# A change to a kernel

A Trainium2 kernel in raw Bass. Each change is traced through the code before it is run; then its result is given, and at the end why.

## The inputs

From the reference program:

~~~python
D_MODEL = 1024
BATCH = 1
SEQ = 256
DEPTH = 2
HEAD_DIM = 64
NSA_HEADS = 8
NSA_KV_GROUPS = 2
NSA_HPG = NSA_HEADS // NSA_KV_GROUPS
MOBA_HEADS = 8
CMP_STRIDE = 16
CMP_LEN = 2 * CMP_STRIDE
CMP_HIDDEN = 128
SEL_BLOCK = 64
SEL_TOPK = 16
WINDOW = 512
MOBA_BLOCK = 256
MOBA_TOPK = 3
Q_CHUNK = 128
ROPE_THETA = 10000.0
D_FF = -(-8 * D_MODEL // (3 * 256)) * 256
NEG = -1e30
FORCE_SCORE = 1e4
NSA_QW = NSA_HEADS * HEAD_DIM
NSA_KVW = NSA_KV_GROUPS * HEAD_DIM
NSA_GATEW = NSA_HEADS * 3
MOBA_W = MOBA_HEADS * HEAD_DIM
BRANCH_GATEW = 2 * D_MODEL
IN_SPLITS = (NSA_QW, NSA_KVW, NSA_KVW, NSA_KVW, NSA_KVW, NSA_KVW, NSA_KVW, NSA_GATEW, MOBA_W, MOBA_W, MOBA_W, BRANCH_GATEW)
IN_COLS = NSA_QW + 6 * NSA_KVW + NSA_GATEW + 3 * MOBA_W + BRANCH_GATEW
CHUNK = 64
Q_BLOCK = 128
MEM_LEN = 256
NORM_EPS = 1e-6
D_FF_2 = 2816
DIFF_HEADS = 4
DIFF_HEAD_DIM = 64
DIFF_V_DIM = 2 * DIFF_HEAD_DIM
SB_HEADS = 8
SB_HEAD_DIM = 64
A_QK_WIDTH = 2 * DIFF_HEADS * DIFF_HEAD_DIM
def setup_inputs(seed=0):
    out = dict(first_inputs(seed))
    for name, value in second_inputs(seed + 1).items():
        if name != "x":
            out[name + "_2"] = value
    return out
def setup_inputs(seed=0):
    import zlib
    import numpy as np
    out = dict(_drawn_inputs(seed))
    spreads = {}
    factors = {'norm_mix': 8.0,
     'norm_ffn': 5.013,
     'nsa_q_gain': 8.0,
     'nsa_k_gain': 8.0,
     'nsa_cmp_pe': 3.975,
     'moba_q_gain': 8.0,
     'moba_k_gain': 8.0,
     'ffn_norm_2': 3.946,
     'mix_norm_2': 3.044,
     'diff_q_norm_2': 7.067,
     'diff_k_norm_2': 7.668,
     'diff_subln_2': 7.844,
     'mla_q_norm_2': 8.0,
     'mla_kv_norm_2': 8.0,
     'mla_qk_norm_q_2': 8.0,
     'mla_qk_norm_k_2': 8.0,
     'xm_norm_2': 8.0,
     'xm_mem_norm_2': 8.0,
     'xm_q_norm_2': 8.0,
     'xm_k_norm_2': 8.0}
    for name, (base, spread) in spreads.items():
        noise = np.random.default_rng([zlib.crc32(name.encode()), seed]).standard_normal(out[name].shape)
        drawn = base * np.exp(spread * noise) if base else spread * noise
        out[name] = __import__('jax').numpy.asarray(drawn.astype(out[name].dtype))
    for name, factor in factors.items():
        out[name] = (out[name] * factor).astype(out[name].dtype)
    return out
~~~

## The kernel

This version passes the check below. Parts that the changes do not touch are left out, as marked.

~~~python
from contextlib import ExitStack
import numpy as np
import concourse.bass as bass
from concourse import mybir
ALU = mybir.AluOpType
ACT = mybir.ActivationFunctionType
AX = mybir.AxisListType
F32 = mybir.dt.float32
F32R = mybir.dt.float32r
I32 = mybir.dt.int32
BF16 = mybir.dt.bfloat16
P = 128
D, S, L = 1024, 256, 2
DC = D // P
TT = S // P
# ... lines 16 to 20 left out
NCMP = S // CMP - 1
# ... lines 22 to 25 left out
MH, MQ, MR, MV = 16, 96, 32, 64
# ... lines 27 to 35 left out
    ("mix", 1): [(1, 6), (1, 7), (1, 8), (1, 9)],
    ("ffn", 1): [(1, 10), (1, 11)],
}
# ... lines 39 to 44 stand in the diff
LAMBDA_INIT = 0.8 - 0.6
CONSTS = (("ident", 128), ("ones", 128), ("tri", 128), ("causal", 384), ("chunked", 384),
          ("strict", 384), ("cmp_add", 32), ("cmp_mul", 32), ("diag", 8), ("cos", 64),
# ... lines 48 to 57 left out
    out, at = {}, 0
# ... lines 59 to 65 left out
class Tally:
# ... lines 67 to 69 left out
    def sig(self, name, *keys, by=1):
        n = self.count[name] = self.count.get(name, 0) + by
        for key in keys:
            assert key not in self.marks, key
            self.marks[key] = (name, n)
        self.last[name.split("_")[0]] = (name, n)
        return self.sems(name), by
    def at(self, key):
        if self.known is None:
            return self.sems("dve_step"), 1
        name, n = self.known[0][key]
        return self.sems(name), n
# ... lines 82 to 84 left out
    def bank(self, key):
        return 0 if self.known is None else self.known[1][key]
def weight_panels(w):
# ... lines 88 to 90 left out
    def group(name, g, a, c0, c1, deep=4):
        v = rows(a)
        depths = deep if isinstance(deep, tuple) else (deep,) * (v.shape[1] // deep)
        assert sum(depths) == v.shape[1]
        for n, depth in enumerate(depths):
            c = sum(depths[0:n])
            out.append(((name, g, n), "split", [(0, v[:, c:c + depth, c0:c1])]))
# ... lines 98 to 145 left out
    for l in range(L):
# ... lines 147 to 153 left out
            wide(("wout", 2), w["ab_w_out_2"][0], 512)
            wide(("xq", 0), w["xm_w_q_2"][0], 512)
            wide(("xkv", 1), w["xm_w_kv_2"][1], 512)
# ... lines 157 to 165 stand in the diff
        half_ffn(1)
    return out
def build(nc, w, known):
# ... lines 169 to 171 left out
    split_no = {key: n for n, key in enumerate(split_keys)}
    panel_no = {key: n for n, (key, _, _) in enumerate(panels)}
    with ExitStack() as ctx:
# ... lines 175 to 181 left out
        tally = Tally(sems, known)
        sig, at, own = tally.sig, tally.at, tally.own
# ... lines 184 to 191 left out
        sq = sb("sq", [P, 2, 512])
        rot = sb("rot", [P, 2, 512])
        tabs = sb("tabs", [P, 5, 2, TT, HD])
# ... lines 195 to 207 left out
        scol = sb("scol", [P, DC])
        gcol = sb("gcol", [P, DC])
# ... lines 210 to 213 left out
        gates = sb("gates", [P, TT, 24])
        wt = sb("wt", [P, TT, 32])
        lam = sb("lam", [P, 4])
# ... lines 217 to 222 stand in the diff
        def overlay(*tensors):
            with ExitStack() as stack:
                return [stack.enter_context(nc.sbuf_tensor(*t)) for t in tensors]
        _, hid_hl = overlay(("gap1", [P, 6144], F32), ("hid_hl", [P, 2, FC, S], F32R))
        _, lat_hl, _, mem_hl = overlay(("gap2", [P, 6144], F32), ("lat_hl", [P, 2, 6, S], F32R),
                                       ("gap3", [P, 5120], F32),
                                       ("mem_hl", [P, 2, DC, S], F32R))
        (y_mix,) = overlay(("y_mix", [P, 2, YL], F32R))
        _, y_ab = overlay(("gap4", [P, 6144], F32), ("y_ab", [P, 2, DC, S], F32R))
# ... lines 232 to 235 left out
        tok = sb("tok", [P, 6144])
        feat = sb("feat", [P, 8192])
        aux = sb("aux", [P, 4096])
        psum = ctx.enter_context(nc.psum_tensor("psum", [P, 8, 512], F32))
# ... lines 240 to 249 left out
        def raw(key, chunks, width):
# ... lines 251 to 262 left out
            def until(self, key, ahead=0, **how):
                last = n = panel_no[key]
                while ahead and n + 1 < len(panels) and panels[n + 1][1] != "raw":
                    n += 1
                    if panels[n][1] == "split":
                        last = n
                        ahead -= 1
                while self.next <= last:
                    name, kind, _ = panels[self.next]
                    if kind == "split":
                        self.one(name, **how)
                    elif kind == "ada" and self.ada is not None:
                        self.ada(name)
                    self.next += 1
# ... lines 277 to 310 left out
        tok_mq, tok_mk = group_of(tok[:, 2048:3584]), group_of(tok[:, 3584:5120])
        mla_t = feat[:, 4096:8192].rearrange("p (b a h s) -> p b a h s", b=2, a=2, s=S)
# ... lines 313 to 373 left out
        def loop_heads(*stages):
            out = []
            for st in stages:
                heads, mask, scale = attention_of(st)
# ... lines 378 to 414 left out
        before = dict(SEQ)
        after = {prev: st for st, prev in SEQ}
        after[prev] = None
# ... lines 418 to 421 left out
        def _(sp):
# ... lines 423 to 438 left out
            sp.wait_ge(sems("out_written"), tally.count["out_written"])
# ... lines 440 to 484 left out
        def _(act):
            def run(out, in_, func, name, *keys, **kw):
                act.activation(out, in_, func, **kw).then_inc(*sig(name, *keys))
# ... lines 488 to 599 left out
            def rsqrts(squared):
                for k, n, width in squared:
                    act.wait_ge(*at(("sq read", k)))
                    rsqrt(rs[:, k % 2, 0:n], ss[:, k % 2, 0:n], width, "act_rs", ("rs", k))
            def copies(job, dst, scale=None):
                act.wait_ge(*at(("full", job)))
                shape = dst.shape
                src = psum[0:shape[0], tally.bank(job), :]
                n = 1
                for d in shape[1:]:
                    n *= d
                src = src[:, 0:n]
                if len(shape) == 3:
                    src = src.rearrange("p (a b) -> p a b", b=shape[2])
                kw = {} if scale is None else {"scale": scale}
                run(dst, src, ACT.Copy, "act_copied", ("copied", job), ("free", job), **kw)
# ... lines 616 to 671 left out
            def first_block(l):
# ... lines 673 to 712 left out
                for i in range(HEADS + LAG + 1):
# ... lines 714 to 721 left out
                    if i == 0:
# ... lines 723 to 726 left out
                        act.wait_ge(*at(("sq read", k - 2)))
# ... lines 728 to 732 left out
                    if i == 1:
                        k = kc_square
                        act.wait_ge(*at(("sq read", k)))
# ... lines 736 to 763 left out
            def ffn(f):
# ... lines 765 to 774 left out
                for i in range(FC):
# ... lines 776 to 783 left out
                    if i >= 2:
                        act.wait_ge(*at(("product", f, i - 2)))
# ... lines 786 to 790 left out
            def diff_mixer():
# ... lines 792 to 796 left out
                def abin_out(i):
                    squared = []
                    if i < 3:
                        splits.until(("abin", i, 1), 2)
                    act.wait_ge(*at(("column done", st)))
# ... lines 802 to 821 left out
                def beside():
                    for i in (3, 4, 5):
                        for n in range(2):
                            for k in range(4):
                                if k == 3 and n == 0:
                                    splits.until(("abin", i, 0), 2)
                                if k == 3 and n == 1:
                                    abin_out(i)
                                yield
# ... lines 831 to 884 left out
            def mla_mixer():
# ... lines 886 to 889 left out
                def latents(name, job, chunks):
                    act.wait_ge(*at(("full", job)))
                    for c in chunks:
                        b = psum[:, tally.bank(job), S * (c % 2):S * (c % 2) + S]
                        run(lat_hl[:, 0, c, :], b, ACT.Copy, "act_hi", ("h hi", name, c),
                            scale=lat_gain(c))
                        run(squares[:, c, :], b, ACT.Square, "act_squares", ("squares", name, c))
                for q in range(2):
# ... lines 898 to 926 stand in the diff
                        b = psum[:, tally.bank(job), :].rearrange("p (h n) -> p h n", n=P)
                        act.wait_ge(*at(("full", job)))
                        run(tok_mk[:, i % 2, t, :, 0:HD], b[:, :, 0:HD], ACT.Copy,
                            "act_tok", ("tok", job), scale=scale)
                        k = n_sq[0]
                        n_sq[0] += 1
                        act.wait_ge(*at(("sq read", k - 2)))
                        run(sq[:, k % 2, 0:4 * HD].rearrange("p (h n) -> p h n", n=HD),
                            b[:, :, 0:HD], ACT.Square, "act_sq", ("sq", k), scale=scale)
# ... lines 936 to 971 stand in the diff
            def cross(l):
                st = ("cross", l)
# ... lines 974 to 976 left out
                squared = []
                act.wait_ge(*at(("column done", st)))
                for t in range(TT):
                    squared += evacuate(((("xq", l), 0), t), [(0, 512, q_x[:, t, :])],
                                        [(0, 4, P, "xq")], rcol[:, 0, t:t + 1])
# ... lines 982 to 1017 left out
        def _(pe):
            holder, opened = {}, {}
            whole = {st for st, _ in SEQ}
            def open_bank(key, pool=ROTATING):
                bank = min(pool, key=lambda b: opened.get(b, -1))
                if bank in holder:
                    pe.wait_ge(*at(("free", holder[bank])))
                holder[bank], opened[bank] = key, len(tally.banks)
                tally.banks[key] = bank
                return psum[:, bank, :]
# ... lines 1028 to 1039 left out
            def stats(st, sq_t, chunks, first=0, b=None):
                b = open_bank(("stats", st)) if b is None else b
                for c in range(first, chunks):
                    pe.wait_ge(*at(("squares", st, c)))
                    mm = pe.matmul(b[:, 0:S], ones, sq_t[:, c, :], start=c == 0,
                                   stop=c == DC - 1 or c == chunks - 1, skip_group_check=True)
                mm.then_inc(*sig("pe_stats", *([] if chunks < DC and first == 0 and st in whole
                                               else [("full", ("stats", st))])))
                return b
            def product(out, wt_hl, act_hl, start, stop, weights_still=True):
                for n, (a, b) in enumerate(((0, 0), (0, 1), (1, 0)) if weights_still else
                                           ((0, 0), (1, 0), (0, 1))):
                    left, right = ((wt_hl[a], act_hl[b]) if weights_still else
                                   (act_hl[b], wt_hl[a]))
                    mm = pe.matmul(out, left, right, start=start and n == 0, stop=stop and n == 2,
                                   skip_group_check=True)
                return mm
            def ada_cols(l, i, pool=ROTATING):
# ... lines 1058 to 1061 left out
                for j in range(4):
                    mm = pe.matmul(b[:, j:j + 1], acc[:, P * j:P * j + P], ones[:, 0:1],
                                   start=True, stop=True)
                mm.then_inc(*sig("pe_ada", ("full", key)))
            def whole_of(steps):
                for _ in steps:
                    pass
            def advance(steps, n):
                for _ in range(n):
                    next(steps, None)
# ... lines 1072 to 1077 left out
            def column_stats(key, chunks):
                b = open_bank(("stats", key), SIDE)
                for t in range(TT):
                    for n, (a, ready) in enumerate(chunks):
                        if t == 0:
                            pe.wait_ge(*at(ready))
                        mm = pe.matmul(b[:, t:t + 1], a[:, P * t:P * t + P], ones[:, 0:1],
                                       start=n == 0, stop=n == len(chunks) - 1)
                mm.then_inc(*sig("pe_stats", ("full", ("stats", key))))
# ... lines 1087 to 1093 left out
            def tokens_steps(name, g, depths, width, pieces, src, ready=None, pool=ROTATING):
                banks = [[open_bank(job(t), pool) for t in range(TT)] for _, _, job in pieces]
                k0 = 0
                for n, depth in enumerate(depths):
                    key = (name, g, n)
                    hl = [part(key, i, depth, width) for i in range(2)]
                    pe.wait_ge(*at(("lo", key)))
                    for k in range(depth):
                        if ready is not None:
                            pe.wait_ge(*at(ready(k0 + k)))
                        for i, (c0, c1, job) in enumerate(pieces):
                            for t in range(TT):
                                last = n == len(depths) - 1 and k == depth - 1
                                mm = product(banks[i][t][:, 0:c1 - c0],
# ... lines 1108 to 1110 left out
                                done = k == depth - 1 and i == len(pieces) - 1 and t == TT - 1
                                keys = [("full", job(t))] * last + [("used", key)] * done
                                if keys:
                                    mm.then_inc(*sig("pe_tokens", *keys))
                        yield
                    k0 += depth
            def features_steps(name, g, depths, width, jobs, src, ready=None, before_last=None,
# ... lines 1118 to 1123 left out
                for n, depth in enumerate(depths):
                    key = (name, g, n)
                    hl = [part(key, i, depth, width) for i in range(2)]
# ... lines 1127 to 1131 left out
                    for k, m in order:
# ... lines 1133 to 1139 left out
                        mm = product(banks[m // 2][:, S * (m % 2):S * (m % 2) + S],
# ... lines 1141 to 1143 left out
                        done = k == depth - 1 and m == 2 * len(jobs) - 1
                        keys = ([("full", jobs[m // 2])] * (last and m % 2 == 1) +
                                [("used", key)] * done)
                        if keys:
                            mm.then_inc(*sig("pe_features", *keys))
# ... lines 1149 to 1162 left out
            def transposes(job, inputs, ready=(), pool=ROTATING):
                b = open_bank(job, pool)
                for key in ready:
                    pe.wait_ge(*at(key))
                at_col = 0
                for a in inputs:
                    n = a.shape[0]
                    m = 1
                    for d in a.shape[1:]:
                        m *= d
                    mm = pe.transpose(b[0:m, at_col:at_col + n], a, ident[0:n, 0:n])
                    at_col += n
                mm.then_inc(*sig("pe_turned", ("full", job)))
# ... lines 1176 to 1179 left out
            def head_steps(heads, scores_need=None, weighted_need=None):
                base = n_att[0]
                n_att[0] += len(heads)
                def scores(i):
# ... lines 1184 to 1191 left out
                    mm.then_inc(*sig("pe_scores", ("full", job)))
# ... lines 1193 to 1219 left out
            def beside(l):
                for i in (4, 5):
                    yield from tokens_steps(("win", l), i, (4, 4), 512,
                                            [(0, 512, lambda t, i=i: (("win", l, i), t))], h,
                                            pool=FILL)
                for i in range(4):
                    yield from features_steps(("gbr", l), i, (4, 4), 512,
                                              [("gbr", l, 2 * i + j) for j in range(2)], h,
                                              pool=FILL)
                for g in range(2):
                    yield from features_steps(("w_up_nsa", l), g, (4,), 512,
                                              [("mixup", l, 0, 2 * g + i) for i in range(2)],
                                              y_mix[:, :, 0:4, :],
                                              (lambda k: ("y lo", ("tr y", l, 0, k // 2)))
                                              if g == 0 else None, pool=FILL)
            def first_block(l):
# ... lines 1236 to 1274 left out
                pe.wait_ge(*at(("copied", ("tr kk", l))))
# ... lines 1276 to 1282 left out
                for i in range(HEADS + LAG + 1):
# ... lines 1284 to 1291 left out
                    if i == 0:
# ... lines 1293 to 1298 left out
                        mm.then_inc(*sig("pe_hidden", ("full", ("kc", l))))
# ... lines 1300 to 1304 left out
                    if i == 3:
                        transposes(("tr kc", l), [kcn[:].rearrange("p g d -> p (g d)")],
                                   [("kc head", l)], SIDE)
                        pe.wait_ge(*at(("copied", ("tr nq", l, 1))))
                        pe.wait_ge(*at(("copied", ("tr kc", l))))
                        for g in range(2):
                            b = open_bank(("cmp scores", l, g), SIDE)
                            for t in range(TT):
                                for j in range(4):
                                    mm = pe.matmul(b[:, 64 * t + 16 * j:64 * t + 16 * j + 16],
# ... lines 1315 to 1317 left out
                            mm.then_inc(*sig("pe_scores", ("full", ("cmp scores", l, g))))
# ... lines 1319 to 1325 left out
                    if i == 7:
                        pe.wait_ge(*at(("cmp weights", l)))
                        b = open_bank(("cmp turn", l), SIDE)
                        for t in range(TT):
                            mm = pe.transpose(b[:, P * t:P * t + P],
                                              cmp_s[:, t, :, :].rearrange("p m n -> p (m n)"),
                                              ident)
                        mm.then_inc(*sig("pe_turned", ("full", ("cmp turn", l))))
                    if i == 8:
                        pe.wait_ge(*at(("copied", ("cmp turn", l))))
# ... lines 1336 to 1407 left out
            def diff_mixer():
# ... lines 1409 to 1418 left out
                def turn_in(a, pool):
                    c = (0, 512, 1536, 2048)[a]
                    ready = ([("head", "ab", a, t) for t in range(TT)] if a < 2 else
                             [("tok", (("abin", a + 1), 1))])
                    for j in range(2):
                        transposes(("tr ab", a, j),
                                   [tok_ab[:, t, c + P * (2 * j + i):c + P * (2 * j + i) + P]
                                    for i in range(2) for t in range(TT)], ready, pool)
# ... lines 1427 to 1429 left out
                pe.wait_ge(*at(("copied", ("tr ab", 1, 1))))
                def beside():
                    for i in (3, 4, 5):
                        yield from abin(i, pool=FILL)
# ... lines 1434 to 1446 left out
                pe.wait_ge(*at(("copied", ("tr ab", 3, 1))))
# ... lines 1448 to 1450 left out
                for i in range(11):
# ... lines 1452 to 1468 left out
                    if i >= 3:
# ... lines 1470 to 1472 left out
                        if n == 0:
                            pe.wait_ge(*at(("tok", (("abin", 5), 1))))
                            open_outs("stick", (4, 5))
                        for t, parts in enumerate((((0, 0),), ((P, 0), (S, 1)))):
                            for k, (o, vt) in enumerate(parts):
                                mm = pe.matmul(psum[:, 4 + t, HD * n:HD * n + HD], wbuf[:, o:o + P],
                                               tok_ab[:, vt, 2560 + HD * n:2560 + HD * n + HD],
                                               start=k == 0, stop=k == len(parts) - 1)
                        mm.then_inc(*sig("pe_out", ("stick pv", n)))
                    advance(more, 2)
                    if i == 9:
                        y_transposes("diff", (0, 1), [("y", "diff normed")], stick)
                whole_of(more)
                mixer_out(0, "diff", y_ab, [("y", "stick")])
# ... lines 1487 to 1568 stand in the diff
                                     [(0, 512, lambda t: ((("xq", l), 0), t))], h,
                                     lambda k: ("h", st, k))
                advance(steps, 4)
                column_stats(st, x_squares(st))
                whole_of(steps)
                def turn_in(a):
                    src = (q_x, kv_x[l])[a]
                    for j in range(2):
                        transposes(("tr x", l, a, j),
                                   [src[:, t, P * (2 * j + i):P * (2 * j + i) + P]
                                    for i in range(2) for t in range(TT)],
                                   [("cross head", l, a, t) for t in range(TT)], SIDE)
# ... lines 1581 to 1585 left out
                pe.wait_ge(*at(("copied", ("tr x", l, 0, 1))))
# ... lines 1587 to 1619 left out
        def _(dve):
# ... lines 1621 to 1630 left out
            def settle():
                dve.wait_ge(*own("dve"))
# ... lines 1633 to 1641 left out
            def split(key, hi_too=False):
# ... lines 1643 to 1649 left out
                if key in dve_makes_hi:
                    dve.wait_ge(*at(("panel", key)))
                    dve.wait_ge(*at(("used", split_keys[n - SPLITS])))
                    dve.tensor_copy(hi, src).then_inc(*sig("dve_step"))
# ... lines 1654 to 1705 left out
            def head_sums(n, width, rows_=P, plus=None, of=sq):
                k = n_sq[0]
                n_sq[0] += 1
                dve.wait_ge(*at(("sq", k)))
# ... lines 1710 to 1713 left out
                dve.tensor_reduce(out, s, AX.X, ALU.add).then_inc(
# ... lines 1715 to 1719 left out
            def column_rstd(key, i, width, times=None):
# ... lines 1721 to 1723 left out
                done = [("column done", key)]
                dve.wait_ge(*at(("full", job) if scaled else ("column", key)))
# ... lines 1726 to 1734 left out
                dve.wait_ge(*at(("column", key)))
# ... lines 1736 to 1753 left out
            def norm_heads(k, job, raw, n, width, key, t1=None, t2=None, gain=None, table=None,
                           by_group=None):
                rows_ = raw.shape[0]
                dve.wait_ge(*at(("tok", job)))
# ... lines 1758 to 1775 left out
            def rotate(raw, n, width, t1, t2, k):
                rows_, half = raw.shape[0], width // 2
                shape = [rows_, n, width]
                b = rot[0:rows_, k % 2, 0:n * width].rearrange("p (h d) -> p h d", d=width)
                tt(b, raw, t2.unsqueeze(1).broadcast_to(shape), ALU.mult)
                tt(raw, raw, t1.unsqueeze(1).broadcast_to(shape), ALU.mult)
                settle()
                tt(raw[:, :, 0:half], raw[:, :, 0:half], b[:, :, half:width], ALU.add)
                tt(raw[:, :, half:width], raw[:, :, half:width], b[:, :, 0:half], ALU.add)
# ... lines 1785 to 1849 left out
                dve.tensor_copy(pos[:, :], pos_i[:, :]).then_inc(*sig("dve_step"))
# ... lines 1851 to 1856 left out
                dve.tensor_copy(ang, cyc).then_inc(*sig("dve_step"))
# ... lines 1858 to 2093 left out
                        dve.tensor_copy(h[:, 0, c:c + 2, :], term).then_inc(*sig("dve_step"))
# ... lines 2095 to 2124 left out
                    dve.tensor_copy(hid_hl[:, 0, i, :], t).then_inc(*sig("dve_step"))
# ... lines 2126 to 2135 left out
            def plain_ffn(f):
# ... lines 2137 to 2146 left out
                def finish(i):
# ... lines 2148 to 2151 left out
                    dve.tensor_copy(hid_hl[:, 0, i, :], t).then_inc(*sig("dve_step"))
# ... lines 2153 to 2187 left out
            def diff_mixer():
# ... lines 2189 to 2193 left out
                dve.tensor_reduce(lam[:, 0:2], rot[:, 0, 0:2 * HD].rearrange(
                    "p (i d) -> p i d", i=2), AX.X, ALU.add).then_inc(*sig("dve_step", "lambda dots"))
# ... lines 2196 to 2198 left out
                for i in range(2):
                    splits.until(("abin", i, 1), 2)
                    ks = [head_sums(8, HD) for t in range(TT)]
                    for t in range(TT):
                        raw = tok_ab[:, t, 512 * i:512 * i + 512].rearrange("p (h d) -> p h d", d=HD)
                        norm_heads(ks[t], (("abin", i), t), raw, 8, HD, ("head", "ab", i, t),
                                   tabs[:, i, 0, t, :], tabs[:, i, 1, t, :], table=("dq", "dk")[i])
                dve.wait_ge(*at(("squares", "mem", DC - 1)))
# ... lines 2207 to 2216 left out
                def beside():
                    for i in (3, 4, 5):
                        for n in range(2):
                            for k in range(4):
                                if k == 3:
                                    splits.until(("abin", i, n), 2)
                                yield
# ... lines 2224 to 2253 left out
                def difference_squares():
# ... lines 2255 to 2258 left out
                    for t, (one, two) in enumerate(maps):
                        dve.tensor_reduce(wt[:, t, 20:24], two, AX.X, ALU.add).then_inc(
# ... lines 2261 to 2280 left out
                for i in range(11):
# ... lines 2282 to 2303 left out
                    if 2 <= i <= 9:
# ... lines 2305 to 2307 left out
                        dve.wait_ge(*at(("raw weight", n)))
# ... lines 2309 to 2334 left out
            def mla_mixer():
# ... lines 2336 to 2339 left out
                def latents(name, job, chunks):
# ... lines 2341 to 2346 left out
                for q in range(2):
                    latents("latq", ("dq", q), (2 * q, 2 * q + 1))
# ... lines 2349 to 2352 left out
                splits.until(("dkv", 0, 1), 1)
                latents("latk", ("dkv", 0), (4, 5))
                tt(squares[:, 4, :], squares[:, 4, :], squares[:, 5, :], ALU.add, "dve_sum",
                   ("squares sum", "latk"))
                gq = row("mla_qk_norm_q_2", MQ)
# ... lines 2358 to 2375 stand in the diff
                        job, kk = (("uq", i), t), ks[t]
                        raw_q = tok_mq[:, i % 2, t]
                        dve.wait_ge(*at(("tok", job)))
                        tt(raw_q[:, :, 0:HD], raw_q[:, :, 0:HD],
                           gq[:, 0:HD].unsqueeze(1).broadcast_to([P, 4, HD]), ALU.mult)
                        rotate(raw_q[:, :, HD:MQ], 4, MR, tabs[:, 2, 0, t, 0:MR],
                               tabs[:, 2, 1, t, 0:MR], kk)
                        refine_heads(kk, 4, MQ)
# ... lines 2384 to 2390 stand in the diff
                        job, kk = (("ukv", i), t), ks[t]
                        raw_k = tok_mk[:, i % 2, t]
                        dve.wait_ge(*at(("tok", job)))
                        tt(raw_k[:, :, 0:HD], raw_k[:, :, 0:HD],
                           gk[:, 0:HD].unsqueeze(1).broadcast_to([P, 4, HD]), ALU.mult)
                        refine_heads(kk, 4, MQ)
                        r4 = rs[:, kk % 2, 0:4]
                        tt(raw_k[:, :, 0:HD], raw_k[:, :, 0:HD], over(r4, 4, HD), ALU.mult)
                        tt(raw_k[:, :, HD:MQ], krope[:, t, 0:1, :].broadcast_to([P, 4, MR]),
# ... lines 2400 to 2405 stand in the diff
                def part_out(i, pv):
                    dve.wait_ge(*at(("pv", pv)))
                    settle()
                    dve.reciprocal(wt[:, :, 8 * i:8 * i + 8], sums[:, 8 * i:8 * i + 8, :].rearrange(
                        "p h t -> p t h")).then_inc(*sig("dve_step"))
                    settle()
                    for t in range(TT):
                        bank = 4 + 2 * i + t
                        tt(y[:, i, t, :].rearrange("p (h d) -> p h d", d=MV),
                           psum[:, bank, :].rearrange("p (h d) -> p h d", d=MV),
                           over(wt[:, t, 8 * i:8 * i + 8], 8, MV), ALU.mult, "dve_y",
                           ("free", ("out", ("mla", 0), bank)), *([("y", f"mla {i}")] if t else []))
# ... lines 2418 to 2433 stand in the diff
                        for j in range(2):
                            y_lo(("tr y", "mla", j), 2 * j, y_ab)
                part_out(1, base + 15)
                mixer_out(1, "mla", y_ab)
            def cross(l):
# ... lines 2439 to 2442 left out
                ks = [head_sums(4, P) for t in range(TT)]
                for t in range(TT):
                    raw = q_x[:, t, :].rearrange("p (h d) -> p h d", d=P)
# ... lines 2446 to 2450 left out
                def pair_out(j, pv):
                    dve.wait_ge(*at(("pv", pv)))
                    settle()
                    dve.reciprocal(wt[:, :, 2 * j:2 * j + 2], sums[:, 2 * j:2 * j + 2, :].rearrange(
                        "p h t -> p t h")).then_inc(*sig("dve_step"))
# ... lines 2456 to 2547 left out
~~~

## The check

Each version is built for the chip and then run in the instruction-level simulator with its race detector on. The run must end, and the outputs must be finite and agree with the reference within bounds. A version can fail by a data race, a semaphore race, a deadlock, NaN or inf, wrong values, a read of memory that it has not written, or a refusal by the build. The simulator fills memory that was never written with NaN and refuses most reads of bytes that still belong to an earlier tile.

## Change 1, to the kernel above

~~~diff
--- before.py
+++ after.py
@@ -39,6 +39,7 @@
 HEADS, LAG, UNITS = 24, 2, 2
 ATT, FILL, SIDE, ROTATING = (0, 1), (2, 3), (6, 7), (0, 1, 2, 3, 4, 5)
 DOWN = (4, 4, 4, 4, 3, 3)
+UPS = (("uq", 0), ("ukv", 0), ("uq", 1), ("ukv", 1), ("uq", 2), ("ukv", 2), ("uq", 3), ("ukv", 3))
 WARM_NORM, WARM_HEAD, WARM_FIRST = 30, 8, 12
 BANKS = 4
 THETA = 10000.0
@@ -157,9 +158,11 @@
         else:
             wide("dq", w["mla_w_dq_2"][0], 512)
             wide("dkv", w["mla_w_dkv_2"][0], 512)
-            for i in range(4):
-                group("uq", i, w["mla_w_uq_2"][0], 384 * i, 384 * i + 384)
-                group("ukv", i, w["mla_w_ukv_2"][0], 512 * i, 512 * i + 512, 2)
+            for name, i in UPS:
+                if name == "uq":
+                    group("uq", i, w["mla_w_uq_2"][0], 384 * i, 384 * i + 384)
+                else:
+                    group("ukv", i, w["mla_w_ukv_2"][0], 512 * i, 512 * i + 512, 2)
             wide(("wout", 3), w["mla_w_o_2"][0], 512)
             wide(("xq", 1), w["xm_w_q_2"][1], 512)
         wide(("wout", 4 + l), w["xm_w_o_2"][l], 512)
@@ -217,6 +220,7 @@
         krope = sb("krope", [P, TT, 2, MR])
         kss = sb("kss", [P, TT])
         kcn = sb("kcn", [16, 2, HD])
+        krope_t = y[0:MR, 0, 0, 0:S]
         rcol = sb("rcol", [P, 4, TT])
         vcol = sb("vcol", [P, TT])
         idle = sb("idle", [P, 512], BF16)
@@ -898,29 +902,33 @@
                     latents("latq", ("dq", q), (2 * q, 2 * q + 1))
                 splits.until(("dkv", 0, 1), 1)
                 latents("latk", ("dkv", 0), (4, 5))
-                act.wait_ge(*at(("column done", st)))
-                for t in range(TT):
-                    job = ("krope", t)
-                    act.wait_ge(*at(("full", job)))
-                    b = psum[:, tally.bank(job), 0:MR]
-                    run(krope[:, t, 0, :], b, ACT.Copy, "act_tok", ("tok", job),
-                        scale=rcol[:, 0, t:t + 1])
-                    run(krope[:, t, 1, :], b, ACT.Square, "act_step", ("krope sq", t),
-                        ("free", job), scale=rcol[:, 0, t:t + 1])
+                copies("krope t", krope_t[:])
                 splits.until(("dkv", 0, 1), 2)
                 column_rstd("latq", 2, 512, True)
+                def rotated():
+                    act.wait_ge(*at(("column done", st)))
+                    act.wait_ge(*at(("full", "krope")))
+                    for t in range(TT):
+                        b = psum[:, tally.bank("krope"), MR * t:MR * t + MR]
+                        run(krope[:, t, 0, :], b, ACT.Copy, "act_tok", ("tok", ("krope", t)),
+                            scale=rcol[:, 0, t:t + 1])
+                        run(krope[:, t, 1, :], b, ACT.Square, "act_step", ("krope sq", t),
+                            *([("free", "krope")] if t else []), scale=rcol[:, 0, t:t + 1])
                 def q_out(i):
                     squared = []
-                    splits.until(("uq", i, 0), 2)
+                    if i < 2:
+                        splits.until(("uq", i, 0), 2)
                     act.wait_ge(*at(("column done", "latq")))
                     for t in range(TT):
                         dst = tok_mq[:, i % 2, t].rearrange("p h n -> p (h n)")
                         squared += evacuate((("uq", i), t), [(0, 384, dst)], [(0, 4, MQ, "q")],
                                             rcol[:, 2, t:t + 1])
+                    splits.until(("uq", i, 0), 2)
                     rsqrts(squared)
                 def kv_up_out(i):
                     squared = []
-                    splits.until(("ukv", i, 0), 2)
+                    if i < 2:
+                        splits.until(("ukv", i, 0), 2)
                     act.wait_ge(*at(("column done", "latk")))
                     for t in range(TT):
                         job, scale = (("ukv", i), t), rcol[:, 3, t:t + 1]
@@ -936,36 +944,48 @@
                         run(mla_v[:, t, 4 * i:4 * i + 4, :], b[:, :, HD:P], ACT.Copy,
                             "act_step", ("mla v", i, t), ("free", job), scale=scale)
                         squared.append((k, 4, MQ))
-                    return squared
-                def turned_in(g):
-                    for a in range(2):
-                        for j in range(2):
-                            copies(("tr mla", a, 2 * g + j),
-                                   mla_t[0:MQ, g % 2, a, 2 * j:2 * j + 2, :])
+                    splits.until(("ukv", i, 0), 2)
+                    rsqrts(squared)
+                def turned_in(a, g):
+                    for j in range(2):
+                        copies(("tr mla", a, 2 * g + j),
+                               mla_t[0:MQ, g % 2, a, 2 * j:2 * j + 2, :])
                 q_out(0)
                 column_rstd("latk", 3, 256, True)
-                rsqrts(kv_up_out(0))
+                kv_up_out(0)
+                rotated()
                 q_out(1)
-                rsqrts(kv_up_out(1))
-                turned_in(0)
+                kv_up_out(1)
+                turned_in(0, 0)
+                turned_in(1, 0)
                 heads = loop_heads(("mla", 0))
                 base = n_att[0]
                 n_att[0] += len(heads)
                 for i in range(len(heads) + LAG + 1):
-                    g, r = i // 4, i % 4
                     if LAG <= i < len(heads) + LAG:
                         turned_copy(heads[i - LAG], base + i - LAG)
                     if i < len(heads):
                         exps(heads[i], base + i, heads[i]["n"])
-                    if g < 2 and r == 1:
-                        q_out(g + 2)
-                    if g < 2 and r == 2:
-                        squared = kv_up_out(g + 2)
-                    if g < 3 and r == 2:
-                        turned_in(g + 1)
-                    if g < 2 and r == 3:
-                        rsqrts(squared)
-                    if i == 14:
+                    if i == 0:
+                        q_out(2)
+                    if i == 1:
+                        kv_up_out(2)
+                    if i == 2:
+                        turned_in(0, 1)
+                    if i == 3:
+                        turned_in(1, 1)
+                    if i == 5:
+                        q_out(3)
+                    if i == 6:
+                        turned_in(0, 2)
+                    if i == 7:
+                        turned_in(1, 2)
+                        kv_up_out(3)
+                    if i == 10:
+                        turned_in(0, 3)
+                    if i == 11:
+                        turned_in(1, 3)
+                    if i == 15:
                         for j in range(2):
                             y_copies(("tr y", "mla", j), 2 * j, y_ab)
                 mixer_out(1, "mla", y_ab)
@@ -1487,82 +1507,92 @@
             def mla_mixer():
                 st = ("mix", 3)
                 steps = features_steps("dq", 0, (4, 4), 512, [("dq", 0), ("dq", 1)], h,
-                                       lambda k: ("h", st, k))
+                                       lambda k: ("h", st, k), apart=True)
                 advance(steps, 4)
                 column_stats(st, x_squares(st))
                 whole_of(steps)
                 latents_and_rotated()
-                def up_q(i, pool=FILL):
+                def up_q(i, pool=ROTATING):
                     return tokens_steps("uq", i, (4,), 384, [(0, 384, lambda t: (("uq", i), t))],
                                         lat_hl[:, :, 0:4, :],
                                         (lambda k: ("h", "latq", k)) if i == 0 else None, pool=pool)
-                def up_kv(i, pool=FILL):
+                def up_kv(i, pool=ROTATING):
                     return tokens_steps("ukv", i, (2,), 512, [(0, 512, lambda t: (("ukv", i), t))],
                                         lat_hl[:, :, 4:6, :],
                                         (lambda k: ("h", "latk", 4 + k)) if i == 0 else None, pool=pool)
-                def turn_in(g):
-                    for a, src in enumerate((tok_mq, tok_mk)):
-                        for j in range(2):
-                            transposes(("tr mla", a, 2 * g + j),
-                                       [src[:, g % 2, t, 2 * j + i, :] for i in range(2)
-                                        for t in range(TT)],
-                                       [("mla head", a, g, t) for t in range(TT)], SIDE)
-                whole_of(up_q(0, ROTATING))
+                def turn_in(a, g, pool):
+                    src = (tok_mq, tok_mk)[a]
+                    for j in range(2):
+                        transposes(("tr mla", a, 2 * g + j),
+                                   [src[:, g % 2, t, 2 * j + i, :] for i in range(2)
+                                    for t in range(TT)],
+                                   [("mla head", a, g, t) for t in range(TT)], pool)
                 column_stats("latq", [(squares[:, 0, :], ("squares sum", "latq"))])
-                whole_of(up_kv(0, ROTATING))
+                whole_of(up_q(0))
                 column_stats("latk", [(squares[:, 4, :], ("squares sum", "latk"))])
-                whole_of(up_q(1, ROTATING))
-                whole_of(up_kv(1, ROTATING))
-                turn_in(0)
-                def beside():
-                    for i in (2, 3):
-                        yield from up_q(i)
-                        yield from up_kv(i)
-                more = beside()
+                whole_of(up_kv(0))
+                transposes("krope", [krope_t[:, P * t:P * t + P] for t in range(TT)],
+                           [("copied", "krope t")], SIDE)
+                whole_of(up_q(1))
+                whole_of(up_kv(1))
+                turn_in(0, 0, SIDE)
+                whole_of(up_q(2, FILL))
+                turn_in(1, 0, SIDE)
+                last_kv, last_q = up_kv(2, FILL), up_q(3, FILL)
+                very_last = up_kv(3, FILL)
                 need = {4 * g: [("copied", ("tr mla", 1, 2 * g + 1))] for g in range(4)}
                 scores, turn, weighted = head_steps(
                     loop_heads(("mla", 0)), need,
                     {0: ([("mla v", 0, 1)], (4, 5)), 4: ([("mla v", 1, 1)], ()),
                      8: ([("mla v", 2, 1)], (6, 7)), 12: ([("mla v", 3, 1)], ())})
                 for i in range(MH + LAG + 1):
-                    g, r = i // 4, i % 4
                     if i < MH:
                         scores(i)
                     if LAG <= i < MH + LAG:
                         turn(i - LAG)
                     if i > LAG:
                         weighted(i - LAG - 1)
-                    if g < 2 and r < 3:
-                        advance(more, 2)
-                    if g < 3 and r == 2:
-                        turn_in(g + 1)
-                    if i == 13:
+                    if i == 1:
+                        whole_of(last_kv)
+                    if i == 2:
+                        turn_in(0, 1, SIDE)
+                    if i == 3:
+                        turn_in(1, 1, SIDE)
+                    if i in (4, 5):
+                        advance(last_q, 2)
+                    if i == 6:
+                        turn_in(0, 2, SIDE)
+                    if i == 7:
+                        turn_in(1, 2, SIDE)
+                        whole_of(very_last)
+                    if i == 10:
+                        turn_in(0, 3, FILL)
+                    if i == 11:
+                        turn_in(1, 3, FILL)
+                    if i == 14:
                         y_transposes("mla", (0, 1), [("y", "mla 0")], (4, 5))
+                whole_of(last_q)
                 mixer_out(1, "mla", y_ab, [("y", "mla 1")])
             def latents_and_rotated():
-                latents = open_bank(("dkv", 0))
-                rotated = [open_bank(("krope", t)) for t in range(TT)]
+                latents, rotated = open_bank(("dkv", 0)), open_bank("krope t")
                 for n in range(2):
                     key = ("dkv", 0, n)
                     hl = [part(key, i, 4, 288) for i in range(2)]
                     pe.wait_ge(*at(("lo", key)))
                     for k in range(4):
                         c = 4 * n + k
+                        moving = [h[:, a, c, :] for a in range(2)]
                         for m in range(2):
                             mm = product(latents[:, S * m:S * m + S],
-                                         [a[:, k, P * m:P * m + P] for a in hl],
-                                         [h[:, a, c, :] for a in range(2)],
+                                         [a[:, k, P * m:P * m + P] for a in hl], moving,
                                          c == 0 and m == 0, c == DC - 1)
                         if c == DC - 1:
                             mm.then_inc(*sig("pe_features", ("full", ("dkv", 0))))
-                        for t in range(TT):
-                            mm = product(rotated[t][:, 0:MR], [a[:, k, 256:288] for a in hl],
-                                         [h[:, a, c, P * t:P * t + P] for a in range(2)],
-                                         c == 0, c == DC - 1, weights_still=False)
-                            keys = ([("full", ("krope", t))] * (c == DC - 1) +
-                                    [("used", key)] * (k == 3 and t == TT - 1))
-                            if keys:
-                                mm.then_inc(*sig("pe_tokens", *keys))
+                        mm = product(rotated[0:MR, 0:S], [a[:, k, 256:288] for a in hl], moving,
+                                     c == 0, c == DC - 1)
+                        keys = ([("full", "krope t")] * (c == DC - 1) + [("used", key)] * (k == 3))
+                        if keys:
+                            mm.then_inc(*sig("pe_features", *keys))
             def cross(l):
                 st = ("cross", l)
                 steps = tokens_steps(("xq", l), 0, (4, 4), 512,
@@ -2358,18 +2388,20 @@
                 gk = row("mla_qk_norm_k_2", MQ)
                 dve.wait_ge(*at(("table", "mlaq")))
                 dve.wait_ge(*at(("table", "mlak")))
-                for t in range(TT):
-                    dve.wait_ge(*at(("krope sq", t)))
-                    dve.tensor_reduce(kss[:, t:t + 1], krope[:, t, 1, :], AX.X,
-                                      ALU.add).then_inc(*sig("dve_step"))
-                    settle()
-                    raw = krope[:, t, 0:1, :]
-                    rotate(raw, 1, MR, tabs[:, 3, 0, t, 0:MR], tabs[:, 3, 1, t, 0:MR], t)
-                    settle()
+                def rotated():
+                    for t in range(TT):
+                        dve.wait_ge(*at(("krope sq", t)))
+                        dve.tensor_reduce(kss[:, t:t + 1], krope[:, t, 1, :], AX.X,
+                                          ALU.add).then_inc(*sig("dve_step"))
+                        settle()
+                        raw = krope[:, t, 0:1, :]
+                        rotate(raw, 1, MR, tabs[:, 3, 0, t, 0:MR], tabs[:, 3, 1, t, 0:MR], t)
+                        settle()
                 splits.until(("dkv", 0, 1), 2)
                 column_rstd("latq", 2, 512, 0)
                 def q_sums(i):
-                    splits.until(("uq", i, 0), 2)
+                    if i < 2:
+                        splits.until(("uq", i, 0), 2)
                     return [head_sums(4, MQ) for t in range(TT)]
                 def q_heads(i, ks):
                     for t in range(TT):
@@ -2384,7 +2416,8 @@
                         tt(raw_q, raw_q, over(rs[:, kk % 2, 0:4], 4, MQ), ALU.mult, "dve_head",
                            ("mla head", 0, i, t))
                 def k_sums(i):
-                    splits.until(("ukv", i, 0), 2)
+                    if i < 2:
+                        splits.until(("ukv", i, 0), 2)
                     return [head_sums(4, HD, plus=kss[:, t:t + 1]) for t in range(TT)]
                 def k_heads(i, ks):
                     for t in range(TT):
@@ -2400,6 +2433,7 @@
                            over(r4, 4, MR), ALU.mult, "dve_head", ("mla head", 1, i, t))
                 q_heads(0, q_sums(0))
                 column_rstd("latk", 3, 256, 0)
+                rotated()
                 k_heads(0, k_sums(0))
                 q_heads(1, q_sums(1))
                 k_heads(1, k_sums(1))
@@ -2418,16 +2452,25 @@
                 heads = loop_heads(("mla", 0))
                 base = len(att_log)
                 for i in range(len(heads) + LAG + 1):
-                    g, r = i // 4, i % 4
                     if i < len(heads):
                         masked(heads[i]["st"], i, heads[i]["mask"], heads[i]["scale"])
-                    if g < 2 and r == 1:
-                        ks = q_sums(g + 2)
-                    if g < 2 and r == 2:
-                        q_heads(g + 2, ks)
-                        ks = k_sums(g + 2)
-                    if g < 2 and r == 3:
-                        k_heads(g + 2, ks)
+                    if i == 0:
+                        ks = q_sums(2)
+                    if i == 1:
+                        splits.until(("uq", 2, 0), 2)
+                        q_heads(2, ks)
+                    if i == 2:
+                        ks = k_sums(2)
+                        splits.until(("ukv", 2, 0), 2)
+                        k_heads(2, ks)
+                    if i == 6:
+                        ks = q_sums(3)
+                        splits.until(("uq", 3, 0), 2)
+                        q_heads(3, ks)
+                    if i == 8:
+                        ks = k_sums(3)
+                        splits.until(("ukv", 3, 0), 2)
+                        k_heads(3, ks)
                     if i == 11:
                         part_out(0, base + 7)
                     if i == 15:
~~~

### Trace

1. Hunks in order.
- `UPS`: a new tuple for the order of the up-projection panels.
- Panel list: `for name, i in UPS` replaces `for i in range(4)`.
- `krope_t = y[0:MR, 0, 0, 0:S]`: a [32, 256] view of `y`.
- ACT: two [128, 32] krope evacuations become `copies("krope t", krope_t[:])` plus a later `rotated()`. `rsqrts` moves inside `kv_up_out`, `turned_in` takes `(a, g)`, and the loop gets a new timetable.
- PE: krope is made features-first in one bank, then transposed to job `"krope"` on SIDE. The timetable and pools change.
- DVE: the krope work becomes `rotated()`, called after `column_rstd("latk", ...)`. Sums and heads get new loop trips.

2. Does the panel order change? `UPS` lists uq0, ukv0, uq1, ukv1, uq2, ukv2, uq3, ukv3. The old loop emitted uq i then ukv i for i = 0..3, the same list. The column ranges (384 and 512 wide) and depths (4 and 2) match, so the split indices are unchanged.

3. Shapes of the krope path. `product(rotated[0:MR, 0:S], [a[:, k, 256:288] ...], moving, c == 0, c == DC - 1)` has a [128, 32] stationary operand and a [128, 256] moving one, giving 32 × 256 fp32, or 1 KiB of one bank. The first product starts at c = 0 in its own bank, so clearing that bank's bits cannot touch `latents`. `copies` takes `psum[0:32, bank, :][:, 0:256]`, equal in shape to `krope_t`. In `transposes`, n = 32 and m = 128, so t = 0 lands in columns 0..31 and t = 1 in 32..63 of 128 partitions. `rotated()` reads `MR * t:MR * t + MR` under the key `"krope"`, the key that `transposes` signs as full. Names and places agree.

4. Is `y` free when `krope_t` is written? ACT waits on `("full", "krope t")`, signed by a PE matmul. Earlier PE transposes of `y` stand before it, and the Trainium skill's TensorE page says matmuls start and complete in program order. The declaration of `y` and any other earlier reader are in lines left out. Later, `part_out(0)` overwrites `y[:, 0, t, :]` after waiting on a `pv` that PE issues long after the krope transposes. The printed lines show no conflict.

5. PE order before the loop: latents, stats latq, up_q(0), stats latk, up_kv(0), krope transposes, up_q(1), up_kv(1), `turn_in(0, 0, SIDE)`, `up_q(2, FILL)`, `turn_in(1, 0, SIDE)`. The krope transposes wait on `("copied", "krope t")`, which ACT signs before `column_rstd("latq", ...)`. PE therefore reaches full for `"krope"` without needing the heads, and signs full for ukv0 before that.

6. Now ACT against DVE around `rotated()`. ACT issues, in order:
- `q_out(0)`
- `column_rstd("latk", 3, 256, True)`
- `kv_up_out(0)`
- `rotated()`

The new end of `kv_up_out` is `splits.until(("ukv", i, 0), 2)` followed by `rsqrts(squared)`. Inside, `rsqrts` does `act.wait_ge(*at(("sq read", k)))` for each k in `squared`.

Numbers: let n_sq be K when mla starts its heads. `q_out(0)` takes K and K+1 for its two evacuations, so `kv_up_out(0)` takes K+2 and K+3, appended by `squared.append((k, 4, MQ))`. Its inner waits `("sq read", k - 2)` are for K and K+1. `rsqrts` then needs `("sq read", K+2)` and `("sq read", K+3)`.

7. Who signs those on DVE? DVE issues:
- `q_heads(0, q_sums(0))`, where two `head_sums` calls take K and K+1
- `column_rstd("latk", 3, 256, 0)`
- `rotated()`
- `k_heads(0, k_sums(0))`

`head_sums` advances n_sq, waits on `("sq", k)` and reduces `sq`. K+2 and K+3 are first taken in `k_sums(0)`, after `rotated()`. The exact key on the reduction is in a line left out, but the square in slot k is read there and nowhere else among the printed lines, and no DVE work on `sq` stands between `q_sums(0)` and `k_sums(0)`.

8. Can DVE pass `rotated()` first? Its first line at t = 0 is `dve.wait_ge(*at(("krope sq", t)))`. That key is signed only by ACT's `rotated()`, in `run(krope[:, t, 1, :], b, ACT.Square, "act_step", ("krope sq", t), ...)`. On ACT this stands after `kv_up_out(0)`, hence after `rsqrts`. The skill's PSUM page calls the ScalarE and VectorE queues strict FIFO, so neither engine can step round its wait.

The cycle is closed: ACT stops at `("sq read", K+2)`, which needs DVE's `k_sums(0)`. DVE stops at `("krope sq", 0)`, which needs ACT's `rotated()`.

9. Could the wait be met by accident through a shared count? `at` returns the cumulative count at which that key was marked, and a later reduction on the semaphore is needed to reach it. DVE's `rotated()` reductions sign `dve_step` with no key, and they come after the blocked wait anyway. Nothing else on DVE runs, so the count cannot climb. The old code had no such cycle: its krope block on both engines stood before `q_out(0)` and `q_heads(0, ...)`, needing only the column result and the krope banks.

10. Remaining places, briefly. ACT's `q_out(3)` at i = 5 waits in `rsqrts` for DVE's `q_sums(3)` at i = 6, after `masked(6)`. PE's scores(6) needs no printed ACT work past `exps` of trip 5, which precedes `q_out(3)`, so this skew appears to resolve. `kv_up_out(3)` at i = 7 waits for `k_sums(3)` at i = 8. Scores(8) needs `("copied", ("tr mla", 1, 5))`, and `turned_in(1, 2)` is issued before `kv_up_out(3)`, so that one resolves too.

11. `mla_t` slot 0 is refilled at i = 6, after scores(3) on PE. Slot 1 is refilled at i = 10, after scores(7). SIDE's last transposes are at i = 7, and banks 6 and 7 become outputs at weighted(8), i = 11. `up_q(3)` has four yields and gets 2 + 2 advances, so its full mark is issued at i = 5. These close. Whether `features_steps` accepts `apart=True` is in a signature line left out.

12. Weighing. The cycle between ACT's `rsqrts` in `kv_up_out(0)` and DVE's `rotated()` depends on no timing and stands on every schedule, before the attention loop begins. No earlier fault appears in the printed lines. The unseen `apart` parameter is one other way to fail sooner, by a refusal. The forecast is that the run stops with ACT and DVE waiting on each other.

Verdict before the run: it deadlocks (chance of passing: 3 in 100).

### Result

The version deadlocked.

~~~text
DeadlockException: Deadlock detected!
simulate(): machine quiescent with 38 timeline(s) still parked — deadlock:
  core 0 I-17549: parked on SemWait { wait: SyncWait { sync_type: semaphore, id: 106, ant_name: Some("dve_lo"), wait_mode: sem_ge_imm, wait_value: Some(275), wait_reg: None }, receive_overhead_ns: 29 }
  core 0 I-24132: parked on SemWait { wait: SyncWait { sync_type: semaphore, id: 121, ant_name: Some("act_step"), wait_mode: sem_ge_imm, wait_value: Some(82), wait_reg: None }, receive_overhead_ns: 7 }
~~~

## Trying a fix

Steps 6 to 8 found this cycle. The park on `act_step` at 82 is likely DVE's `("krope sq", 0)` wait, and `dve_lo` at 275 likely PE waiting for a later panel's split. A repair must issue ACT's `rotated()` before the wait in `kv_up_out(0)`.

~~~diff
--- before.py
+++ after.py
@@ -953,6 +953,6 @@
                 q_out(0)
                 column_rstd("latk", 3, 256, True)
+                rotated()
                 kv_up_out(0)
-                rotated()
                 q_out(1)
                 kv_up_out(1)
~~~

ACT's `rotated()` needs only the column result and PE's krope transposes. PE reaches those through panels uq 0 and ukv 0, already split, and likely through banks already freed. DVE then passes `rotated()` and reaches `k_sums(0)`, so `rsqrts` can finish. The later skews at trips 1, 5 and 7 appear to resolve, as each needed score precedes the wait. The main risk is a race or deadlock in left-out lines that the first stop hid. Chance of passing: 83 in 100.

The patched version passed the check.

The pass confirms that the patched order removes the cycle with the change's layout, pools and timetable kept; the patched version was not run on a chip. It does not confirm which waits the message's two parked lines were. In the patched order ACT leaves the full `ukv` 0 banks until the krope transposes are done. Taking `rsqrts(squared)` out of `kv_up_out` and calling it after `rotated()` would also take this wait out of the cycle; that version was not run. The freed banks in the forecast were a guess at left-out lines.

## Why change 1 failed

The rule is in the code: each engine's stream puts a wait ahead of the instruction that the other engine needs. The Trainium skill's PSUM page calls both queues strict FIFO, so neither wait can be passed.

Before the change, both engines handled krope before any heads, and no wait for a head's sums stood in front of it. A chip would hang too, since its in-order queues meet the same circular waits.

The trace in hindsight. The forecast before the first run was right, by the right cause; steps 6 to 8 decided it. The doubt of step 12 about `apart=True` is settled, since the program built and ran. Step 7 rested on a left-out line for the `("sq read", k)` key, and step 4 on unseen uses of `y`. The patched version's pass shows no race reported on `y` in the simulator. The timetable skews that step 10 found to resolve, `q_out(3)` and `kv_up_out(3)`, also stand in the patched version, which ran to the end.

To carry over. When a wait is moved to the end of a helper, or a block is moved past one, write both engines' new issue orders side by side and check that each wait's signer does not stand behind a wait on the first engine's later work.
